# A change to a kernel

A Trainium2 kernel in Tile. Each change is traced through the code before it is run; then its result is given, and at the end why.

## The inputs

From the reference program:

~~~python
D_MODEL = 1024
BATCH = 1
SEQ = 128
DEPTH = 2
DEC_BATCH = 1
DEC_SEQ = 1024
PAST_LEN = 128
GRID_W = 64
EPS = 1e-6
ROPE_BASE = 10000.0
BLOCK = 128
NEG_INF = -1e30
D_RNN = 1024
RNN_BLOCKS = 8
RNN_BW = D_RNN // RNN_BLOCKS
CONV_W = 4
CONV_LEFT = (CONV_W - 1) // 2
LRU_C = 8.0
MLA_HEADS = 8
MLA_NOPE = 64
MLA_ROPE = 32
MLA_V = 64
Q_LORA = 384
KV_LORA = 256
MLA_WIDTH = MLA_HEADS * MLA_V
SWA_HEADS = 8
SWA_KV_HEADS = 2
SWA_GROUPS = SWA_HEADS // SWA_KV_HEADS
SWA_HD = 64
WINDOW = 128
SWA_WIDTH = SWA_HEADS * SWA_HD
N_BRANCH = 3
D_IN = (2 * D_RNN + Q_LORA + KV_LORA + MLA_ROPE + MLA_WIDTH
        + SWA_HEADS * SWA_HD + 2 * SWA_KV_HEADS * SWA_HD + SWA_WIDTH + N_BRANCH * D_MODEL)
kernel_name = "hybrid_flow_backbone_step"
~~~

The reference program's inputs, by name, type and shape:

~~~text
x_prompt: float32 [1, 128, 1024]
x_sample: float32 [1, 1024, 1024]
cache_mla_ckv: float32 [1, 2, 128, 256]
cache_mla_krope: float32 [1, 2, 128, 32]
cache_swa_k: float32 [1, 2, 128, 2, 64]
cache_swa_v: float32 [1, 2, 128, 2, 64]
state_rglru: float32 [1, 2, 2, 1024]
c: float32 [1, 1024]
c_ctx: float32 [1024]
w_mod: float32 [2, 1024, 3072]
b_mod: float32 [2, 3072]
g_norm: float32 [2, 1024]
w_in: float32 [2, 1024, 7584]
conv_w: float32 [2, 4, 1024]
conv_b: float32 [2, 1024]
lru_wa: float32 [2, 2, 8, 128, 128]
lru_ba: float32 [2, 2, 1024]
lru_wi: float32 [2, 2, 8, 128, 128]
lru_bi: float32 [2, 2, 1024]
lru_lam: float32 [2, 2, 1024]
mla_q_norm: float32 [2, 384]
mla_w_uq: float32 [2, 384, 768]
mla_kv_norm: float32 [2, 256]
mla_w_ukv: float32 [2, 256, 1024]
swa_sink: float32 [2, 8]
w_br_rnn: float32 [2, 1024, 1024]
w_br_mla: float32 [2, 512, 1024]
w_br_swa: float32 [2, 512, 1024]
w_out: float32 [2, 1024, 1024]
final_norm: float32 [1024]
~~~

## The kernel

This version passes the check below. Parts that the changes do not touch are left out, as marked.

~~~python
from contextlib import ExitStack
import numpy as np
import concourse.bass as bass
import concourse.tile as tile
from concourse import mybir
from concourse.masks import make_identity
F32 = mybir.dt.float32
F32R = mybir.dt.float32r
ACT = mybir.ActivationFunctionType
ALU = mybir.AluOpType
AX = mybir.AxisListType
PSUM = bass.MemoryType.PSUM
DRAM = bass.MemoryType.DRAM
P = 128
D = 1024
KT = 8
T = 1152
NL = 1024
NT = 9
CH = 384
NCH = 3
# ... lines 22 to 27 left out
R_QN, R_KN, R_SINK, R_N = 0, 384, 640, 648
# ... lines 29 to 35 left out
def _backbone(ctx, tc, nc, a, depth):
    def pool(name, bufs=1, side="left", space=None, stack=ctx):
        kw = {} if space is None else {"space": space}
        if space is None:
            kw["side"] = side
        return stack.enter_context(tc.tile_pool(name=name, bufs=bufs, reuse_waits="tile", **kw))
# ... lines 42 to 44 left out
    psd = pool("psd", bufs=2, space=PSUM)
    def f(x):
        return x.bitcast(F32)
    def split(hi, lo, src, hi_eng="act", lo_eng="dve"):
        if hi_eng == "act":
            nc.scalar.copy(out=hi, in_=src)
        elif hi_eng == "dve":
            nc.vector.tensor_copy(out=hi, in_=src)
        else:
            nc.gpsimd.tensor_copy(out=hi, in_=src)
        eng = nc.vector if lo_eng == "dve" else nc.gpsimd
        eng.tensor_tensor(out=lo, in0=src, in1=f(hi), op=ALU.subtract)
    def wload(src, nk, n, nm, lo_eng="pool", fp=None):
        raw = wp.tile([P, 8, P], F32, tag="wr", name=f"wr_{nm}")
        wq, t = (wp, "w") if fp is None else (fp, "f")
        hi = wq.tile([P, 8, P], F32R, tag=t + "h", name=f"wh_{nm}")
        lo = wq.tile([P, 8, P], F32R, tag=t + "l", name=f"wl_{nm}")
        def view(t):
            return t.rearrange("p k n -> p (k n)")[:, 0:nk * n].rearrange("p (k n) -> p k n", k=nk)
        raw, hi, lo = view(raw), view(hi), view(lo)
        nc.sync.dma_start(out=raw, in_=src)
        split(hi, lo, raw, "act", lo_eng)
        return hi, lo
# ... lines 68 to 74 left out
    ident = base.tile([P, P], F32, name="ident")
    make_identity(nc, ident)
    ident_r = base.tile([P, P], F32R, name="ident_r")
# ... lines 78 to 90 left out
    mask = base.tile([P, 2, P], F32R, name="mask")
# ... lines 92 to 103 left out
    def prepare(l, fp=None):
        sv = base.tile([P, V_N], F32, tag="sv", name=f"sv{l}", bufs=2)
# ... lines 106 to 111 left out
        def unit(c, q):
            def setup():
                st["w"] = wload(a["w_mod"][l, c, q], 2, 512, f"wm{l}_{c}_{q}", "dve" if fp is None and q % 2 else "pool", fp)
                return st["w"]
            def piece(w):
                wh, wl = w
                if q == 0:
                    st["ps"] = psd.tile([P, 512], F32, tag="d", name=f"mod{l}_{c}")
                ps = st["ps"]
                for k in range(2):
                    kk = 2 * q + k
# ... lines 123 to 133 left out
                nc.vector.tensor_tensor(
                    out=mo[:, :, 0:2], in0=mo[:, :, 0:2],
                    in1=sv[:, V_BMOD + 4 * c:V_BMOD + 4 * c + 4].unsqueeze(2).to_broadcast([P, 4, 2]), op=ALU.add)
                nc.vector.tensor_tensor(out=mod[:, 4 * c:4 * c + 4], in0=mo[:, :, 0:2], in1=mo[:, :, 2:4], op=ALU.add)
                if c == 3:
                    nc.vector.scalar_tensor_tensor(
                        out=ga, in0=mod[:, 8:16, :], scalar=1.0,
                        in1=sv[:, V_G:V_G + 8].unsqueeze(2).to_broadcast([P, 8, 2]), op0=ALU.add, op1=ALU.mult)
            return setup, [piece]
        def decay():
            lam = sv[:, V_LAM:V_LAM + 16]
            na = base.tile([P, 16], F32, tag="sp", name=f"na{l}", bufs=6)
            nc.vector.scalar_tensor_tensor(out=na, in0=lam, scalar=-1.0, in1=lam, op0=ALU.mult, op1=ALU.min)
            ex = base.tile([P, 16], F32, tag="sp", name=f"ex{l}", bufs=6)
            nc.gpsimd.tensor_tensor(out=ex, in0=e_t, in1=na, op=ALU.pow)
            den = base.tile([P, 16], F32, tag="sp", name=f"den{l}", bufs=6)
            nc.vector.tensor_scalar(out=den, in0=ex, scalar1=2.0, scalar2=None, op0=ALU.add)
            nc.vector.reciprocal(out=den, in_=den)
            s = base.tile([P, 16], F32, tag="sp", name=f"s{l}", bufs=6)
            nc.vector.tensor_tensor(out=s, in0=ex, in1=den, op=ALU.mult)
            s2 = base.tile([P, 16], F32, tag="sp", name=f"s2{l}", bufs=6)
            nc.vector.tensor_tensor(out=s2, in0=s, in1=s, op=ALU.mult)
            acc = base.tile([P, 16], F32, tag="sp", name=f"acc{l}", bufs=6)
            nc.vector.memset(acc, 1.0 / 17.0)
            for n in (15, 13, 11, 9, 7, 5, 3, 1):
                nc.vector.tensor_tensor(out=acc, in0=acc, in1=s2, op=ALU.mult)
                nc.vector.tensor_scalar(out=acc, in0=acc, scalar1=1.0 / n, scalar2=None, op0=ALU.add)
            nc.vector.tensor_tensor(out=acc, in0=acc, in1=s, op=ALU.mult)
            ng = base.tile([P, 16], F32, tag="sp", name=f"ng{l}", bufs=6)
            nc.vector.tensor_scalar(out=ng, in0=lam, scalar1=-4.0, scalar2=0.0, op0=ALU.mult, op1=ALU.max)
# ... lines 164 to 169 stand in the diff
        return ((0, NL - 2 * CH, 0), (NL - 2 * CH, CH, 1))
    def rstd_of(sp, pp, ptag, xt, nm):
        acc = sp.tile([P, CH], F32, tag="ssa", name=f"ssa{nm}")
        for k in range(KT):
            if k == 0:
                nc.scalar.activation(out=acc, in_=xt[:, 0], func=ACT.Square)
                continue
            sq = sp.tile([P, CH], F32, tag="sq", name=f"sq{nm}_{k}", bufs=2)
            nc.scalar.activation(out=sq, in_=xt[:, k], func=ACT.Square)
            nc.vector.tensor_tensor(out=acc, in0=acc, in1=sq, op=ALU.add)
        ps = pp.tile([P, 512], F32, tag=ptag, name=f"ss{nm}")
        r3 = sp.tile([P, 3], F32, tag="r3", name=f"r3{nm}", bufs=2)
        for i in range(3):
            nc.tensor.matmul(ps[:, i:i + 1], acc[:, i * P:(i + 1) * P], ones[:, 0:1], start=True, stop=True)
        nc.vector.tensor_scalar(out=r3, in0=ps[:, 0:3], scalar1=1.0 / D, scalar2=EPS, op0=ALU.mult, op1=ALU.add)
        nc.gpsimd.tensor_tensor(out=r3, in0=r3, in1=mhalf.to_broadcast([P, 3]), op=ALU.pow)
        dg = sp.tile([P, 3, P], F32, tag="dg", name=f"dg{nm}")
        for i in range(3):
            nc.vector.tensor_scalar(out=dg[:, i], in0=ident, scalar1=r3[:, i:i + 1], scalar2=None, op0=ALU.mult)
        ps = pp.tile([P, 512], F32, tag=ptag, name=f"rb{nm}")
        for i in range(3):
            nc.tensor.matmul(ps[:, i * P:(i + 1) * P], ones, dg[:, i], start=True, stop=True)
        rs = sp.tile([P, CH], F32, tag="rs", name=f"rs{nm}")
        nc.scalar.copy(out=rs, in_=ps[:, 0:CH])
        return rs
    def make_h(sp, pp, ptag, hp, xt, c, L, nm):
        rs = rstd_of(sp, pp, ptag, xt, nm)
        hh = hp.tile([P, KT, CH], F32R, tag=f"h{c}", name=f"hh{nm}")
        hl = hp.tile([P, KT, CH], F32R, tag=f"l{c}", name=f"hl{nm}")
        for k in range(KT):
            ht = sp.tile([P, CH], F32, tag="ht", name=f"ht{nm}_{k}", bufs=2)
            nc.vector.tensor_tensor(out=ht, in0=xt[:, k], in1=rs, op=ALU.mult)
# ... lines 202 to 207 left out
    for setup, pieces in mod_units:
# ... lines 209 to 213 left out
    with tc.tile_pool(name="init", bufs=2, reuse_waits="tile") as sp:
# ... lines 215 to 218 left out
    for l in range(depth):
        sv = L["sv"]
# ... lines 221 to 223 left out
        gs_d = dr.tile([P, 4, T], F32, name=f"gs{l}")
        sg_d = [dr.tile([P, T], F32, name=f"sg{l}_{m}") for m in range(24)]
        u_d = [dr.tile([P, T], F32, name=f"u{l}_{m}") for m in range(8)]
# ... lines 227 to 229 left out
        qs_d = dr.tile([NT, P, 512], F32, name=f"qs{l}")
        kv_d = dr.tile([NT, P, 256], F32, name=f"kv{l}")
        ym_d = [dr.tile([P, T], F32, name=f"ym{l}_{m}") for m in range(4)]
        ys_d = dr.tile([P, 4, T], F32, name=f"ys{l}")
# ... lines 234 to 238 left out
        def in_unit(tag, m, evac, fp=None):
            def setup():
                return wload(a["w_fm"][l, m], KT, P, f"in{l}_{m}", fp=fp)
            def piece(c, w):
                wh, wl = w
                ps = psr.tile([P, 512], F32, tag=tag, name=f"in{l}_{m}_{c}")
                mm3(ps[:, 0:CH], [((wh[:, k], wl[:, k]), hchunk(k, c)) for k in range(KT)])
                evac(c, ps[:, 0:CH])
            return setup, [lambda w, c=c: piece(c, w) for c in range(NCH)]
        with ExitStack() as rst:
# ... lines 249 to 340 left out
                def setup():
                    wh = tp.tile([P, KT, 384], F32R, tag="twh", name=f"twh{l}_{gi}")
                    wl = tp.tile([P, KT, 384], F32R, tag="twl", name=f"twl{l}_{gi}")
                    for q in range(4):
                        raw = wp.tile([P, 8, P], F32, tag="wr", name=f"twr{l}_{gi}_{q}")
                        raw = raw.rearrange("p a b -> p (a b)")[:, 0:2 * n].rearrange("p (k n) -> p k n", k=2)
                        nc.sync.dma_start(out=raw, in_=a["w_tm"][l, :, 2 * q:2 * q + 2, off:off + n])
                        split(wh[:, 2 * q:2 * q + 2, 0:n], wl[:, 2 * q:2 * q + 2, 0:n], raw, "act", "pool")
                    return wh, wl
                def piece(t, w):
                    wh, wl = w
                    ps = psr.tile([P, 512], F32, tag="b", name=f"tm{l}_{gi}_{t}")
                    mm3(ps[:, 0:n], [(htok(k, t), (wh[:, k, 0:n], wl[:, k, 0:n])) for k in range(KT)])
                    evac(t, ps[:, 0:n])
                return setup, [lambda w, t=t: piece(t, w) for t in range(NT)]
            def rms_row(ps, n, off, out, nm):
                ss = ep.tile([P, 1], F32, tag="ss", name=f"ss{nm}")
# ... lines 358 to 375 left out
            def rope_rows(ps, nb, t, ct, st, out, nm):
                b3 = ps.rearrange("p (b e) -> p b e", e=64)
                o3 = out.rearrange("p (b e) -> p b e", e=64)
                tmp = ep.tile([P, 256], F32, tag="rt", name=f"rt{nm}")
# ... lines 380 to 398 left out
            def ev_kv(t, ps):
                o = ep.tile([P, 384], F32, tag="eo", name=f"okv{l}_{t}")
                if t < 8:
                    rope_rows(ps[:, 0:128], 2, t, 0, 1, o[:, 0:128], f"k{l}_{t}")
                    nc.scalar.copy(out=o[:, 128:256], in_=ps[:, 128:256])
                else:
                    nc.scalar.copy(out=o[:, 0:256], in_=ps)
                    nc.sync.dma_start(out=a["o_k"][l], in_=o[:, 0:128])
                    nc.sync.dma_start(out=a["o_v"][l], in_=o[:, 128:256])
                nc.sync.dma_start(out=kv_d[t], in_=o[:, 0:256])
            def ev_silu(dst):
                def go(c, ps):
# ... lines 411 to 413 left out
                    nc.sync.dma_start(out=dst[:, c * CH:(c + 1) * CH], in_=o)
                return go
            def ev_sig(dst):
                def go(c, ps):
                    o = ep.tile([P, 384], F32, tag="eo", name="osg")
                    nc.scalar.activation(out=o, in_=ps, func=ACT.Sigmoid)
                    nc.sync.dma_start(out=dst[:, c * CH:(c + 1) * CH], in_=o)
                return go
            tms = (ev_cq, ev_ck, ev_qs(0), ev_qs(1), ev_kv)
            Ln, mod_units, decay = prepare(l + 1, fp) if l + 1 < depth else (None, [], None)
            if decay:
                decay()
            fill = []
            for i in range(5):
                fill.append(tm_unit(i, tms[i]))
                if i < 4:
                    fill.append(in_unit("b", 16 + i, ev_silu(gm_d[i]), fp))
                    fill.append(in_unit("b", 20 + i, ev_silu(gs_d[:, i]), fp))
# ... lines 432 to 447 stand in the diff
                for ft in range(8):
                    for i in range(18):
                        next(R)
                        for _ in range(RF[i]):
                            next(F, None)
                for _ in F:
                    pass
# ... lines 455 to 479 stand in the diff
            yp = pool(f"yrp{l}", stack=mst)
            sp = pool(f"yrs{l}", bufs=3, stack=mst)
            ps6 = pool(f"ps6{l}", bufs=4, space=PSUM, stack=mst)
            ys = []
            for k in range(8):
                raw = sp.tile([P, T], F32, tag="yraw", name=f"yraw{l}_{k}", bufs=2)
                nc.sync.dma_start(out=raw, in_=yr_d[k])
                yh = yp.tile([P, T], F32R, tag=f"yh{k}", name=f"yh{l}_{k}")
# ... lines 488 to 494 stand in the diff
            nc.sync.dma_start(out=krt, in_=a["rope_k"])
            cqh = mp.tile([P, 3, T], F32R, name=f"cqh{l}")
            cql = mp.tile([P, 3, T], F32R, name=f"cql{l}")
            ckh = mp.tile([P, 2, 1280], F32R, name=f"ckh{l}")
            ckl = mp.tile([P, 2, 1280], F32R, name=f"ckl{l}")
            def tr_group(n, dst_h, dst_l, srcs, nm):
                ps = psd.tile([P, 512], F32, tag="d", name=f"tr{nm}")
                for i, s in enumerate(srcs):
                    nc.tensor.transpose(ps[:, i * P:(i + 1) * P], s, ident)
                w = len(srcs) * P
                nc.scalar.copy(out=dst_h, in_=ps[:, 0:w])
                nc.vector.tensor_tensor(out=dst_l, in0=ps[:, 0:w], in1=f(dst_h), op=ALU.subtract)
            for g0 in range(0, NT, 3):
                raws = []
                for t in range(g0, g0 + 3):
                    r = mprep.tile([P, 384], F32, tag="rcq", name=f"rcq{l}_{t}", bufs=3)
                    nc.sync.dma_start(out=r, in_=cq_d[t])
                    raws.append(r)
# ... lines 513 to 515 left out
            for g0 in range(0, 10, 2):
                raws = []
                for t in range(g0, g0 + 2):
                    r = mprep.tile([P, 384], F32, tag="rcq", name=f"rck{l}_{t}", bufs=3)
                    src = ck_d[t] if t < 8 else (a["c_ckv"][l] if t == 8 else ck_d[8])
                    nc.sync.dma_start(out=r[:, 0:256], in_=src)
                    raws.append(r)
# ... lines 523 to 538 left out
            KK = []
            for d in range(3):
                KK.append((mp.tile([P, 1280], F32R, name=f"kh{l}_{d}"), mp.tile([P, 1280], F32R, name=f"kl{l}_{d}")))
            for g0 in range(0, 10, 2):
# ... lines 543 to 545 left out
                cs = slice(g0 * P, (g0 + 2) * P)
                for d in range(3):
                    rs = slice(64, 128) if d == 0 else slice(0, 64)
# ... lines 549 to 563 left out
            def gen_k(p):
                wh, wl = wload(a["w_uk"][l, p], 2, P, f"uk{l}_{p}")
                def piece(c0, c1):
                    ps = psd.tile([P, 512], F32, tag="d", name=f"k{l}_{p}_{c0}")
                    n = c1 - c0
                    mm3(ps[:, 0:n], [((wh[:, k], wl[:, k]), (ckh[:, k, c0:c1], ckl[:, k, c0:c1])) for k in range(2)])
                    for d in range(2):
                        rs = slice(64 * d, 64 * d + 64)
                        kh, kl = kk_of(2 * p + d)
                        nc.scalar.copy(out=kh[rs, c0:c1], in_=ps[rs, 0:n])
                        nc.vector.tensor_tensor(out=kl[rs, c0:c1], in0=ps[rs, 0:n], in1=f(kh[rs, c0:c1]), op=ALU.subtract)
# ... lines 575 to 580 left out
                def piece(c):
                    cs = slice(c * CH, (c + 1) * CH)
                    ps = psd.tile([P, 512], F32, tag="d", name=f"q{l}_{h}_{c}")
                    mm3(ps[:, 0:CH], [((wh[:, k], wl[:, k]), (cqh[:, k, cs], cql[:, k, cs])) for k in range(3)])
                    qf = mq.tile([P, CH], F32, tag="qf", name=f"qf{l}_{h}_{c}")
                    nc.vector.tensor_tensor(out=qf, in0=ps[:, 0:CH], in1=tab[:, h % 2, cs], op=ALU.mult)
                    split(qh[:, cs], ql[:, cs], qf, "act", "pool")
# ... lines 588 to 591 left out
                def piece(t):
                    ps = psd.tile([P, 512], F32, tag="d", name=f"v{l}_{g}_{t}")
                    cs = slice(t * P, (t + 1) * P)
                    mm3(ps[:, 0:256], [((ckh[:, k, cs], ckl[:, k, cs]), (wh[:, k], wl[:, k])) for k in range(2)])
                    v = mq.tile([P, 4, P], F32R, tag="v", name=f"v{l}_{g}_{t}", bufs=11)
                    p4 = ps[:, 0:256].rearrange("p (h e) -> p h e", e=64)
                    for d in range(2):
                        ho = 64 * d
                        nc.scalar.copy(out=v[:, d::2, ho:ho + 64], in_=p4[:, d::2, :])
                    for d in range(2):
                        ho, lo = 64 * d, 64 * (1 - d)
                        nc.vector.tensor_tensor(out=v[:, d::2, lo:lo + 64], in0=p4[:, d::2, :],
                                                in1=f(v[:, d::2, ho:ho + 64]), op=ALU.subtract)
                    st["V", g][t] = v
# ... lines 606 to 611 left out
                    pts.append(mq.tile([P, P], F32, tag="pc", name=f"pc{l}_{h}"))
# ... lines 613 to 617 left out
                mxs = [mq.tile([P, 8], F32, tag="mx", name=f"mx{l}_{h}_{pr}_{i}", bufs=6) for i in range(3)]
# ... lines 619 to 658 left out
            def attend_pieces(u):
                h, pr = u
                V = st["V", h // 4]
                pts = st.pop(("p", u))
                n = 384 if pr == 3 else 256
                nm = f"{l}_{h}_{pr}"
                cs = slice(pr * 256, pr * 256 + n)
                d = h % 2
                rs, ro = slice(64 * d, 64 * d + 64), slice(64 - 64 * d, 128 - 64 * d)
                parts = {}
                def tr(j):
                    ps = psd.tile([P, 512], F32, tag="d", name=f"pt{nm}_{j}")
                    w = 0
                    for k in (2 * j, 2 * j + 1):
                        for q in range(2):
                            if k < 9:
                                nc.tensor.transpose(ps[:, w:w + P], pts[q][:, k * P:(k + 1) * P], ident)
                                w += P
                    if j == 4 and pr == 3:
                        nc.tensor.transpose(ps[:, w:w + P], pts[2], ident)
                        w += P
                    ph = mq.tile([P, 512], F32R, tag="ph", name=f"ph{nm}_{j}", bufs=4)
                    pl = mq.tile([P, 512], F32R, tag="pl", name=f"pl{nm}_{j}", bufs=4)
                    nc.scalar.copy(out=ph[:, 0:w], in_=ps[:, 0:w])
                    nc.vector.tensor_tensor(out=pl[:, 0:w], in0=ps[:, 0:w], in1=f(ph[:, 0:w]), op=ALU.subtract)
                    parts[j] = (ph, pl)
                def pv(j):
                    if j == 0:
                        parts["O"] = pso.tile([P, 512], F32, tag="o", name=f"o{nm}")
                    O = parts["O"]
# ... lines 689 to 698 left out
                    tmp = mq.tile([P, CH], F32, tag="ot", name=f"ot{nm}", bufs=1)
                    gt = mq.tile([P, CH], F32, tag="gt", name=f"gt{nm}")
                    nc.sync.dma_start(out=gt[rs, 0:n], in_=gm_d[h // 2][rs, cs])
                    nc.scalar.copy(out=tmp[rs, 0:n], in_=O[ro, 0:n])
                    yt = mq.tile([P, CH], F32, tag="y", name=f"y{nm}", bufs=1)
                    nc.vector.tensor_tensor(out=yt[rs, 0:n], in0=O[rs, 0:n], in1=tmp[rs, 0:n], op=ALU.add)
                    nc.gpsimd.tensor_tensor(out=yt[rs, 0:n], in0=yt[rs, 0:n], in1=gt[rs, 0:n], op=ALU.mult)
                    nc.sync.dma_start(out=ym_d[h // 2][rs, cs], in_=yt[rs, 0:n])
                return [lambda j=j: tr(j) for j in range(5)], [lambda j=j: pv(j) for j in range(5)]
            units = [(h, pr) for h in range(8) for pr in range(4)]
            with tc.manual_schedule(engines={mybir.EngineType.PE}):
                for pc in gen_k(0) + gen_q(0) + gen_v(0):
                    pc()
                for pc in soft_pieces(units[0])[0]:
                    pc()
                extra, tail = [], []
                for i, u in enumerate(units):
                    h, pr = u
                    S, C = soft_pieces(units[i + 1]) if i + 1 < len(units) else ([], [])
                    if pr == 0 and h < 7:
                        q = gen_q(h + 1)
                        k = gen_k((h + 1) // 2) if h % 2 else []
                        extra = [[q[j]] + k[j:j + 1] for j in range(3)]
                    E = extra.pop(0) if extra else []
                    E = C + E
                    W = gen_v(1) if u == (3, 3) else []
                    Tp, Vp = attend_pieces(u)
                    order = (S[0:2] + tail[0:1] + S[2:3] + tail[1:2] + Tp[0:1] + S[3:4] + Tp[1:2] + S[4:5] + Vp[0:1] + W[0:2] +
                             Tp[2:3] + S[5:6] + Vp[1:2] + W[2:4] + Tp[3:4] + E[0:1] + Vp[2:3] + W[4:6] + E[1:2] + Tp[4:5] + E[2:])
                    tail = Vp[3:]
                    if W or i + 1 == len(units):
                        order += tail + W[6:]
                        tail = []
                    for pc in order:
# ... lines 733 to 884 stand in the diff
        UH = [hp.tile([P, KT, CH], F32R, tag=f"h{c}", name=f"uh{l}_{c}") for c in range(NCH)]
        UL = [hp.tile([P, KT, CH], F32R, tag=f"l{c}", name=f"ul{l}_{c}") for c in range(NCH)]
        ps6 = pool(f"psf{l}", bufs=6, space=PSUM, stack=fst)
        with ExitStack() as wst:
            ysp = pool(f"ysp{l}", stack=wst)
            sp = pool(f"sws{l}", bufs=3, stack=wst)
            ysw = []
            for k in range(4):
                raw = sp.tile([P, T], F32, tag="yraw", name=f"ysraw{l}_{k}", bufs=2)
                nc.sync.dma_start(out=raw, in_=ys_d[:, k, :])
                yh = ysp.tile([P, T], F32R, name=f"ysh{l}_{k}")
                yl = ysp.tile([P, T], F32R, name=f"ysl{l}_{k}")
                split(yh, yl, raw, "act", "pool")
# ... lines 898 to 904 stand in the diff
        fp = pool(f"fp{l}", stack=fst)
        H2 = [None] * NCH
        for chunks in ((0, 1), (2,)):
            xn = {c: fp.tile([P, KT, CH], F32, tag="xn", name=f"xn{l}_{c}", bufs=2) for c in chunks}
            for m in range(KT):
                wh, wl = wload(a["w_out"][l, m], KT, P, f"wo{l}_{m}_{chunks[0]}")
                for c in chunks:
                    cs = slice(c * CH, (c + 1) * CH)
                    xo = fp.tile([P, CH], F32, tag="xo", name=f"xo{l}_{m}_{c}", bufs=3)
                    nc.sync.dma_start(out=xo, in_=xsrc[:, m, cs])
                    ps = ps6.tile([P, 512], F32, tag="f", name=f"wo{l}_{m}_{c}")
                    mm3(ps[:, 0:CH], [((wh[:, k], wl[:, k]), (UH[c][:, k], UL[c][:, k])) for k in range(KT)])
                    for s0, s1, w in segs(c):
                        nc.vector.scalar_tensor_tensor(out=xn[c][:, m, s0:s1], in0=ps[:, s0:s1],
                                                       scalar=L["mod"][:, 16 + m, w:w + 1], in1=xo[:, s0:s1],
                                                       op0=ALU.mult, op1=ALU.add)
                    if not last:
                        nc.sync.dma_start(out=xdr[:, m, cs], in_=xn[c][:, m])
            for c in chunks:
                if not last:
                    H2[c] = make_h(fp, ps6, "f", hp, xn[c], c, Ln, f"h{l}_{c}")
                else:
                    rs = rstd_of(fp, ps6, "f", xn[c], f"y{c}")
                    for k in range(KT):
                        nc.vector.scalar_tensor_tensor(out=xn[c][:, k], in0=xn[c][:, k], scalar=fn[:, k:k + 1], in1=rs,
                                                       op0=ALU.mult, op1=ALU.mult)
                        nc.sync.dma_start(out=a["o_y"][:, k, c * CH:(c + 1) * CH], in_=xn[c][:, k])
# ... lines 932 to 935 left out
        L = Ln
    nc.sync.dma_start(out=a["o_rg"], in_=rg)
def _tables():
    def tables(rot):
        rows = NL // 64
# ... lines 941 to 950 left out
    cs, ss = tables(64)
# ... lines 952 to 965 left out
    mask = np.stack([lowm, upm], axis=1)
# ... lines 967 to 980 left out
        lead, kk, n = w.shape[:-2], w.shape[-2] // P, w.shape[-1] // P
# ... lines 982 to 1006 left out
    sv = np.zeros((dep, P, V_N), np.float32)
# ... lines 1008 to 1014 left out
    rows = np.concatenate([i["mla_q_norm"], i["mla_kv_norm"], i["swa_sink"]], axis=1)
# ... lines 1016 to 1046 left out
~~~

## The check

Each version is built for the chip and then run in the instruction-level simulator with its race detector on. The run must end, and the outputs must be finite and agree with the reference within bounds. A version can fail by a data race, a semaphore race, a deadlock, NaN or inf, wrong values, a read of memory that it has not written, or a refusal by the build. The simulator fills memory that was never written with NaN and refuses most reads of bytes that still belong to an earlier tile. Tile gives a tile its slot at its first write; tiles of one tag take their slots in the order in which the code first writes them, while other ready work may be reordered; a deadlock over slots is found when the kernel is built.

## Change 1, to the kernel above

~~~diff
--- before.py
+++ after.py
@@ -164,6 +164,16 @@
             nc.vector.scalar_tensor_tensor(out=s4, in0=acc, scalar=8.0, in1=ng, op0=ALU.mult, op1=ALU.add)
             nc.vector.tensor_scalar(out=m8, in0=s4, scalar1=-2.0, scalar2=None, op0=ALU.mult)
         return {"sv": sv, "mod": mod, "ga": ga, "s4": s4, "m8": m8}, [unit(c, q) for c in range(6) for q in range(4)], decay
+    def stream(units):
+        w = units[0][0]()
+        for i, (_, pieces) in enumerate(units):
+            nxt = None
+            for j, pc in enumerate(pieces):
+                if j == 0 and i + 1 < len(units):
+                    nxt = units[i + 1][0]()
+                pc(w)
+                yield
+            w = nxt
     def segs(c):
         if c < 2:
             return ((0, CH, 0),)
@@ -432,16 +442,6 @@
             for m in range(24):
                 fill.append(in_unit("b", 24 + m, ev_sig(sg_d[m]), fp))
                 fill += mod_units[m:m + 1]
-            def stream(units):
-                w = units[0][0]()
-                for i, (_, pieces) in enumerate(units):
-                    nxt = None
-                    for j, pc in enumerate(pieces):
-                        if j == 0 and i + 1 < len(units):
-                            nxt = units[i + 1][0]()
-                        pc(w)
-                        yield
-                    w = nxt
             F = stream(fill)
             R = stream([u for ft in range(8) for u in rnn_units(ft)])
             with tc.manual_schedule(engines={mybir.EngineType.PE}):
@@ -455,25 +455,38 @@
                 for _ in R:
                     pass
         hst.close()
-        def merge(pp, tag, sp, name, nk, wsrc, ys, br, first, store):
-            for m in range(8):
-                wh, wl = wload(wsrc[m], nk, P, f"{name}{l}_{m}")
-                for c in range(NCH):
+        def merge(pp, tag, sp, name, nk, wsrc, ys, br, first, whole, store):
+            def unit(m):
+                r = {}
+                def setup():
+                    return wload(wsrc[m], nk, P, f"{name}{l}_{m}")
+                def load(tag, src, c):
+                    if not whole:
+                        t = sp.tile([P, CH], F32, tag=tag, name=f"{tag}{name}{l}_{m}_{c}")
+                        nc.sync.dma_start(out=t, in_=src[:, c * CH:(c + 1) * CH])
+                        return t
+                    if c == 0:
+                        r[tag] = sp.tile([P, T], F32, tag=tag, name=f"{tag}{name}{l}_{m}", bufs=2)
+                        nc.sync.dma_start(out=r[tag], in_=src)
+                    return r[tag][:, c * CH:(c + 1) * CH]
+                def piece(c, w):
+                    wh, wl = w
                     cs = slice(c * CH, (c + 1) * CH)
-                    sg = sp.tile([P, CH], F32, tag="msg", name=f"msg{name}{l}_{m}_{c}")
-                    nc.sync.dma_start(out=sg, in_=sg_d[8 * br + m][:, cs])
-                    uo = None
-                    if not first:
-                        uo = sp.tile([P, CH], F32, tag="muo", name=f"muo{name}{l}_{m}_{c}")
-                        nc.sync.dma_start(out=uo, in_=u_d[m][:, cs])
+                    sg = load("msg", sg_d[8 * br + m], c)
+                    uo = None if first else load("muo", u_d[m], c)
                     ps = pp.tile([P, 512], F32, tag=tag, name=f"mg{name}{l}_{m}_{c}")
                     mm3(ps[:, 0:CH], [((wh[:, k], wl[:, k]), (ys[k][0][:, cs], ys[k][1][:, cs])) for k in range(nk)])
                     nc.vector.tensor_tensor(out=sg, in0=ps[:, 0:CH], in1=sg, op=ALU.mult)
                     if not first:
                         nc.gpsimd.tensor_tensor(out=sg, in0=sg, in1=uo, op=ALU.add)
-                    store(m, c, cs, sg)
-        def store_u(m, c, cs, sg):
-            nc.sync.dma_start(out=u_d[m][:, cs], in_=sg)
+                    if store is not None:
+                        store(m, c, cs, sg)
+                    elif not whole:
+                        nc.sync.dma_start(out=u_d[m][:, cs], in_=sg)
+                    elif c == NCH - 1:
+                        nc.sync.dma_start(out=u_d[m], in_=r["msg"])
+                return setup, [lambda w, c=c: piece(c, w) for c in range(NCH)]
+            return stream([unit(m) for m in range(8)])
         with ExitStack() as ast:
             mp = pool(f"mla{l}", side="right", stack=ast)
             mst = ExitStack()
@@ -488,7 +501,8 @@
                 yl = yp.tile([P, T], F32R, tag=f"yl{k}", name=f"yl{l}_{k}")
                 split(yh, yl, raw, "act", "dve")
                 ys.append((yh, yl))
-            merge(ps6, "b", sp, "rnn", 8, a["w_br_rnn"][l], ys, 0, True, store_u)
+            for _ in merge(ps6, "b", sp, "rnn", 8, a["w_br_rnn"][l], ys, 0, True, False, None):
+                pass
             pst = ExitStack()
             mprep = pool(f"mprep{l}", bufs=2, side="right", stack=pst)
             krt = mprep.tile([P, 8, 2, 32], F32, name=f"krt{l}", bufs=1)
@@ -733,152 +747,195 @@
                         pc()
         with ExitStack() as sst:
             ymp = pool(f"ymp{l}", side="right", stack=sst)
-            sp = pool(f"mgs{l}", bufs=3, side="right", stack=sst)
-            with ExitStack() as qst:
-                swp = pool(f"swa{l}", stack=qst)
-                sq = pool(f"swaq{l}", bufs=2, stack=qst)
-                psw = pool(f"psw{l}", bufs=1, space=PSUM, stack=qst)
-                QT = [swp.tile([P, T], F32R, name=f"qt{l}_{h}") for h in range(8)]
-                KH = [swp.tile([P, 1280], F32R, name=f"skh{l}_{g}") for g in range(2)]
-                KL = [swp.tile([P, 1280], F32R, name=f"skl{l}_{g}") for g in range(2)]
-                VV = swp.tile([P, 10, 2, P], F32R, name=f"sv{l}")
-                snk = swp.tile([P, 8], F32, name=f"snk{l}")
-                nc.sync.dma_start(out=snk, in_=a["rows"][l][:, R_SINK:R_SINK + 8])
-                for t in range(10):
-                    kk = sq.tile([P, 2, 2, 64], F32, tag="kk", name=f"kk{l}_{t}")
-                    vv = sq.tile([P, 2, 64], F32, tag="vv", name=f"vv{l}_{t}")
-                    if t == 8:
-                        ks, vs = a["c_k"][l], a["c_v"][l]
+            sp = pool(f"mgs{l}", bufs=2, side="right", stack=sst)
+            swp = pool(f"swa{l}", stack=sst)
+            sq = pool(f"swaq{l}", bufs=2, stack=sst)
+            psw = pool(f"psw{l}", bufs=1, space=PSUM, stack=sst)
+            KH = [swp.tile([P, 1280], F32R, name=f"skh{l}_{g}") for g in range(2)]
+            KL = [swp.tile([P, 1280], F32R, name=f"skl{l}_{g}") for g in range(2)]
+            VV = swp.tile([P, 10, 2, P], F32R, name=f"sv{l}")
+            snk = swp.tile([P, 8], F32, name=f"snk{l}")
+            qt, soft = {}, {}
+            def kv_src(t):
+                if t == 8:
+                    return a["c_k"][l], a["c_v"][l]
+                s = kv_d[min(t, 8)]
+                return s[:, 0:P], s[:, P:2 * P]
+            def q_load(t):
+                qr = sq.tile([P, 8, 2, 64], F32, tag="qr", name=f"qr{l}_{t}")
+                for i in range(2):
+                    nc.sync.dma_start(out=qr[:, :, i, :], in_=qs_d[t].rearrange("p (h e) -> p h e", e=64))
+                qt["raw", t] = qr
+            def k_load(t0):
+                kk = sq.tile([P, 2, 2, 2, 64], F32, tag="kk", name=f"kk{l}_{t0}")
+                for t in (t0, t0 + 1):
+                    for i in range(2):
+                        nc.sync.dma_start(out=kk[:, t - t0, :, i, :], in_=kv_src(t)[0].rearrange("p (g e) -> p g e", g=2))
+                qt["k", t0] = kk
+            def v_load():
+                vr = sq.tile([P, 10, P], F32, tag="vr", name=f"vr{l}", bufs=1)
+                nc.sync.dma_start(out=vr[:, 0:8], in_=kv_d[0:8].rearrange("t p e -> p t e")[:, :, P:2 * P])
+                for t in (8, 9):
+                    nc.sync.dma_start(out=vr[:, t], in_=kv_src(t)[1])
+                for g in range(2):
+                    nc.scalar.copy(out=VV[:, :, g, 64 * g:64 * g + 64], in_=vr[:, :, 64 * g:64 * g + 64])
+                for g in range(2):
+                    nc.vector.tensor_tensor(out=VV[:, :, g, 64 - 64 * g:128 - 64 * g], in0=vr[:, :, 64 * g:64 * g + 64],
+                                            in1=f(VV[:, :, g, 64 * g:64 * g + 64]), op=ALU.subtract)
+            def k_prep(t0):
+                kk = qt.pop(("k", t0))
+                ps = psd.tile([P, 512], F32, tag="d", name=f"skt{l}_{t0}")
+                for g in range(2):
+                    for i in range(2):
+                        o = (2 * g + i) * P
+                        nc.tensor.transpose(ps[:, o:o + P], kk[:, i, g].rearrange("p a e -> p (a e)"), ident)
+                cs = slice(t0 * P, (t0 + 2) * P)
+                for g in range(2):
+                    nc.scalar.copy(out=KH[g][:, cs], in_=ps[:, 256 * g:256 * g + 256])
+                for g in range(2):
+                    nc.vector.tensor_tensor(out=KL[g][0:64, cs], in0=ps[0:64, 256 * g:256 * g + 256], in1=f(KH[g][0:64, cs]),
+                                            op=ALU.subtract)
+            def q_prep(t, g):
+                qr = qt["raw", t]
+                q = sq.tile([P, 512], F32R, tag="qt", name=f"qt{l}_{t}_{g}", bufs=5)
+                ps = psd.tile([P, 512], F32, tag="d", name=f"sqt{l}_{t}_{g}")
+                for i in range(4):
+                    nc.tensor.transpose(ps[:, i * P:(i + 1) * P], qr[:, 4 * g + i].rearrange("p a e -> p (a e)"), ident)
+                nc.scalar.copy(out=q, in_=ps)
+                nc.vector.tensor_tensor(out=q[64:128], in0=ps[64:128], in1=f(q[64:128]), op=ALU.subtract)
+                qt[t, g] = q
+            def blocks_of(n):
+                return [b for b in (n - 1, n, n + 1) if 0 <= b < 8] + [8] if n < 8 else [9]
+            def s_soft(n, g):
+                blocks = blocks_of(n)
+                w = len(blocks) * P
+                mx = sq.tile([P, 4, 4], F32, tag="mx", name=f"smx{l}_{n}_{g}", bufs=4)
+                pts = []
+                soft[n, g] = pts
+                runs = []
+                for i, b in enumerate(blocks):
+                    if runs and runs[-1][1] + runs[-1][2] == b:
+                        runs[-1][2] += 1
                     else:
-                        s = kv_d[t if t < 8 else 8]
-                        ks, vs = s[:, 0:128], s[:, 128:256]
-                    nc.sync.dma_start(out=kk[:, :, 0, :], in_=ks.rearrange("p (g e) -> p g e", g=2))
-                    nc.sync.dma_start(out=vv, in_=vs.rearrange("p (g e) -> p g e", g=2))
-                    nc.gpsimd.tensor_copy(out=kk[:, :, 1, :], in_=kk[:, :, 0, :])
-                    for g in range(2):
-                        ps = psd.tile([P, 512], F32, tag="d", name=f"skt{l}_{t}_{g}")
-                        nc.tensor.transpose(ps[:, 0:P], kk[:, g].rearrange("p a e -> p (a e)"), ident)
-                        cs = slice(t * P, (t + 1) * P)
-                        nc.scalar.copy(out=KH[g][:, cs], in_=ps[:, 0:P])
-                        nc.vector.tensor_tensor(out=KL[g][0:64, cs], in0=ps[0:64, 0:P], in1=f(KH[g][0:64, cs]), op=ALU.subtract)
-                        ho, lo = 64 * g, 64 - 64 * g
-                        nc.scalar.copy(out=VV[:, t, g, ho:ho + 64], in_=vv[:, g])
-                        nc.vector.tensor_tensor(out=VV[:, t, g, lo:lo + 64], in0=vv[:, g], in1=f(VV[:, t, g, ho:ho + 64]), op=ALU.subtract)
-                for t in range(NT):
-                    qr = sq.tile([P, 8, 2, 64], F32, tag="qr", name=f"qr{l}_{t}", bufs=1)
-                    nc.sync.dma_start(out=qr[:, :, 0, :], in_=qs_d[t].rearrange("p (h e) -> p h e", e=64))
-                    nc.gpsimd.tensor_copy(out=qr[:, :, 1, :], in_=qr[:, :, 0, :])
-                    for h0 in range(0, 8, 4):
-                        ps = psd.tile([P, 512], F32, tag="d", name=f"sqt{l}_{t}_{h0}")
+                        runs.append([i, b, 1])
+                def head(j):
+                    h = 4 * g + j
+                    S = psw.tile([P, 512], F32, tag="s", name=f"ss{l}_{n}_{h}", bufs=3)
+                    q = qt[n, g][:, j * P:(j + 1) * P]
+                    for i, b, cnt in runs:
+                        o = S[:, i * P:(i + cnt) * P]
+                        ks = slice(b * P, (b + cnt) * P)
+                        msk = [(ii, blocks[ii]) for ii in range(i, i + cnt)
+                               if n < 8 and blocks[ii] < 8 and abs(blocks[ii] - n) == 1]
+                        nc.tensor.matmul(o, q, KH[g][:, ks], start=True, stop=False)
+                        nc.tensor.matmul(o, q[0:64], KL[g][0:64, ks], start=False, stop=not msk)
+                        for z, (ii, bb) in enumerate(msk):
+                            nc.tensor.matmul(S[:, ii * P:(ii + 1) * P], ident_r, mask[:, 0 if bb == n - 1 else 1, :],
+                                             start=False, stop=z == len(msk) - 1)
+                    nc.vector.tensor_reduce(out=mx[:, 0, j:j + 1], in_=S[:, 0:w], axis=AX.X, op=ALU.max)
+                    nc.vector.tensor_scalar(out=mx[:, 0, j:j + 1], in0=mx[:, 0, j:j + 1], scalar1=snk[:, h:h + 1],
+                                            scalar2=-1.0, op0=ALU.max, op1=ALU.mult)
+                    pt = sq.tile([P, 512], F32, tag="pt", name=f"spt{l}_{n}_{h}", bufs=12)
+                    nc.scalar.activation(out=pt[:, 0:w], in_=S[:, 0:w], func=ACT.Exp, bias=mx[:, 0, j:j + 1],
+                                         accum_out=mx[:, 1, j:j + 1])
+                    pts.append(pt)
+                    if j == 3:
+                        nc.vector.tensor_tensor(out=mx[:, 2], in0=snk[:, 4 * g:4 * g + 4], in1=mx[:, 0], op=ALU.add)
+                        nc.scalar.activation(out=mx[:, 2], in_=mx[:, 2], func=ACT.Exp)
+                        nc.vector.tensor_tensor(out=mx[:, 1], in0=mx[:, 1], in1=mx[:, 2], op=ALU.add)
+                        nc.vector.reciprocal(out=mx[:, 3], in_=mx[:, 1])
                         for i in range(4):
-                            nc.tensor.transpose(ps[:, i * P:(i + 1) * P], qr[:, h0 + i].rearrange("p a e -> p (a e)"), ident)
-                        cs = slice(t * P, (t + 1) * P)
-                        for i in range(4):
-                            q = QT[h0 + i]
-                            pv = ps[:, i * P:(i + 1) * P]
-                            nc.scalar.copy(out=q[:, cs], in_=pv)
-                            nc.vector.tensor_tensor(out=q[64:128, cs], in0=pv[64:128], in1=f(q[64:128, cs]), op=ALU.subtract)
-                def blocks_of(n):
-                    return [b for b in (n - 1, n, n + 1) if 0 <= b < 8] + [8] if n < 8 else [9]
-                sst2 = {}
-                def s_soft(n, g):
-                    blocks = blocks_of(n)
-                    w = len(blocks) * P
-                    mx = sq.tile([P, 4, 4], F32, tag="mx", name=f"smx{l}_{n}_{g}", bufs=4)
-                    pts = []
-                    sst2[n, g] = pts
-                    runs = []
-                    for i, b in enumerate(blocks):
-                        if runs and runs[-1][1] + runs[-1][2] == b:
-                            runs[-1][2] += 1
-                        else:
-                            runs.append([i, b, 1])
-                    def head(j):
-                        h = 4 * g + j
-                        S = psw.tile([P, 512], F32, tag="s", name=f"ss{l}_{n}_{h}", bufs=3)
-                        q = QT[h][:, n * P:(n + 1) * P]
-                        for i, b, cnt in runs:
-                            o = S[:, i * P:(i + cnt) * P]
-                            ks = slice(b * P, (b + cnt) * P)
-                            msk = [(ii, blocks[ii]) for ii in range(i, i + cnt)
-                                   if n < 8 and blocks[ii] < 8 and abs(blocks[ii] - n) == 1]
-                            nc.tensor.matmul(o, q, KH[g][:, ks], start=True, stop=False)
-                            nc.tensor.matmul(o, q[0:64], KL[g][0:64, ks], start=False, stop=not msk)
-                            for z, (ii, bb) in enumerate(msk):
-                                nc.tensor.matmul(S[:, ii * P:(ii + 1) * P], ident_r, mask[:, 0 if bb == n - 1 else 1, :],
-                                                 start=False, stop=z == len(msk) - 1)
-                        nc.vector.tensor_reduce(out=mx[:, 0, j:j + 1], in_=S[:, 0:w], axis=AX.X, op=ALU.max)
-                        nc.vector.tensor_scalar(out=mx[:, 0, j:j + 1], in0=mx[:, 0, j:j + 1], scalar1=snk[:, h:h + 1],
-                                                scalar2=-1.0, op0=ALU.max, op1=ALU.mult)
-                        pt = sq.tile([P, 512], F32, tag="pt", name=f"spt{l}_{n}_{h}", bufs=9)
-                        nc.scalar.activation(out=pt[:, 0:w], in_=S[:, 0:w], func=ACT.Exp, bias=mx[:, 0, j:j + 1],
-                                             accum_out=mx[:, 1, j:j + 1])
-                        pts.append(pt)
-                        if j == 3:
-                            nc.vector.tensor_tensor(out=mx[:, 2], in0=snk[:, 4 * g:4 * g + 4], in1=mx[:, 0], op=ALU.add)
-                            nc.scalar.activation(out=mx[:, 2], in_=mx[:, 2], func=ACT.Exp)
-                            nc.vector.tensor_tensor(out=mx[:, 1], in0=mx[:, 1], in1=mx[:, 2], op=ALU.add)
-                            nc.vector.reciprocal(out=mx[:, 3], in_=mx[:, 1])
-                            for i in range(4):
-                                nc.gpsimd.tensor_scalar(out=pts[i][:, 0:w], in0=pts[i][:, 0:w], scalar1=mx[:, 3, i:i + 1],
-                                                        scalar2=1.0, op0=ALU.mult, op1=ALU.mult)
-                    return [lambda j=j: head(j) for j in range(4)]
-                def s_attend(n, g):
-                    blocks = blocks_of(n)
-                    nb = len(blocks)
-                    pts = sst2.pop((n, g))
-                    if g == 0:
-                        gt = sq.tile([P, 4, P], F32, tag="gt", name=f"sgt{l}_{n}")
-                        nc.sync.dma_start(out=gt, in_=gs_d[:, :, n * P:(n + 1) * P])
-                        yt = sq.tile([P, 4, P], F32, tag="yt", name=f"syt{l}_{n}")
-                        sst2["y", n] = (gt, yt)
-                    gt, yt = sst2["y", n]
-                    parts = {}
-                    def tr(i):
-                        ps = psd.tile([P, 512], F32, tag="d", name=f"spt{l}_{n}_{g}_{i}")
-                        for j in range(4):
-                            nc.tensor.transpose(ps[:, j * P:(j + 1) * P], pts[j][:, i * P:(i + 1) * P], ident)
-                        ph = sq.tile([P, 512], F32R, tag="ph", name=f"sph{l}_{n}_{g}_{i}", bufs=4)
-                        pl = sq.tile([P, 512], F32R, tag="pl", name=f"spl{l}_{n}_{g}_{i}", bufs=4)
-                        split(ph, pl, ps, "act", "dve")
-                        parts[i] = (ph, pl)
-                    def pv(i):
-                        if i == 0:
-                            parts["O"] = psw.tile([P, 512], F32, tag="o", name=f"so{l}_{n}_{g}", bufs=1)
-                        O = parts["O"]
-                        ph, pl = parts[i]
-                        nc.tensor.matmul(O, VV[:, blocks[i], g], ph, start=i == 0, stop=False)
-                        nc.tensor.matmul(O, VV[:, blocks[i], g], pl, start=False, stop=i == nb - 1)
-                        if i < nb - 1:
-                            return
-                        rs, ro = slice(64 * g, 64 * g + 64), slice(64 - 64 * g, 128 - 64 * g)
-                        tmp = sq.tile([P, 512], F32, tag="ot", name=f"sot{l}_{n}_{g}", bufs=1)
-                        nc.scalar.copy(out=tmp[rs], in_=O[ro])
-                        nc.vector.tensor_tensor(out=yt[rs].rearrange("p a b -> p (a b)"), in0=O[rs], in1=tmp[rs], op=ALU.add)
-                        if g == 1:
-                            nc.gpsimd.tensor_tensor(out=yt, in0=yt, in1=gt, op=ALU.mult)
-                            nc.sync.dma_start(out=ys_d[:, :, n * P:(n + 1) * P], in_=yt)
-                    return [lambda i=i: tr(i) for i in range(nb)], [lambda i=i: pv(i) for i in range(nb)]
-                su = [(n, g) for n in range(NT) for g in range(2)]
-                with tc.manual_schedule(engines={mybir.EngineType.PE}):
-                    for pc in s_soft(*su[0]):
+                            nc.gpsimd.tensor_scalar(out=pts[i][:, 0:w], in0=pts[i][:, 0:w], scalar1=mx[:, 3, i:i + 1],
+                                                    scalar2=1.0, op0=ALU.mult, op1=ALU.mult)
+                return [lambda j=j: head(j) for j in range(4)]
+            def s_attend(n, g):
+                blocks = blocks_of(n)
+                nb = len(blocks)
+                pts = soft.pop((n, g))
+                if g == 0:
+                    gt = sq.tile([P, 4, P], F32, tag="gt", name=f"sgt{l}_{n}")
+                    nc.sync.dma_start(out=gt, in_=gs_d[:, :, n * P:(n + 1) * P])
+                    yt = sq.tile([P, 4, P], F32, tag="yt", name=f"syt{l}_{n}")
+                    soft["y", n] = (gt, yt)
+                gt, yt = soft["y", n]
+                parts = {}
+                def tr(i):
+                    ps = psd.tile([P, 512], F32, tag="d", name=f"spt{l}_{n}_{g}_{i}")
+                    for j in range(4):
+                        nc.tensor.transpose(ps[:, j * P:(j + 1) * P], pts[j][:, i * P:(i + 1) * P], ident)
+                    ph = sq.tile([P, 512], F32R, tag="ph", name=f"sph{l}_{n}_{g}_{i}", bufs=4)
+                    pl = sq.tile([P, 512], F32R, tag="pl", name=f"spl{l}_{n}_{g}_{i}", bufs=4)
+                    split(ph, pl, ps, "act", "dve")
+                    parts[i] = (ph, pl)
+                def pv(i):
+                    if i == 0:
+                        parts["O"] = psw.tile([P, 512], F32, tag="o", name=f"so{l}_{n}_{g}", bufs=1)
+                    O = parts["O"]
+                    ph, pl = parts[i]
+                    nc.tensor.matmul(O, VV[:, blocks[i], g], ph, start=i == 0, stop=False)
+                    nc.tensor.matmul(O, VV[:, blocks[i], g], pl, start=False, stop=i == nb - 1)
+                    if i < nb - 1:
+                        return
+                    rs, ro = slice(64 * g, 64 * g + 64), slice(64 - 64 * g, 128 - 64 * g)
+                    tmp = sq.tile([P, 512], F32, tag="ot", name=f"sot{l}_{n}_{g}", bufs=1)
+                    nc.scalar.copy(out=tmp[rs], in_=O[ro])
+                    nc.vector.tensor_tensor(out=yt[rs].rearrange("p a b -> p (a b)"), in0=O[rs], in1=tmp[rs], op=ALU.add)
+                    if g == 1:
+                        nc.gpsimd.tensor_tensor(out=yt, in0=yt, in1=gt, op=ALU.mult)
+                        nc.sync.dma_start(out=ys_d[:, :, n * P:(n + 1) * P], in_=yt)
+                return [lambda i=i: tr(i) for i in range(nb)], [lambda i=i: pv(i) for i in range(nb)]
+            nc.sync.dma_start(out=snk, in_=a["rows"][l][:, R_SINK:R_SINK + 8])
+            k_load(0)
+            q_load(0)
+            k_load(2)
+            q_load(1)
+            ym = []
+            for k in range(4):
+                raw = sp.tile([P, T], F32, tag="yraw", name=f"ymraw{l}_{k}", bufs=1)
+                nc.sync.dma_start(out=raw, in_=ym_d[k])
+                yh = ymp.tile([P, T], F32R, name=f"ymh{l}_{k}")
+                yl = ymp.tile([P, T], F32R, name=f"yml{l}_{k}")
+                split(yh, yl, raw, "act", "pool" if k % 2 else "dve")
+                ym.append((yh, yl))
+            M = merge(psw, "m", sp, "mla", 4, a["w_br_mla"][l], ym, 1, False, True, None)
+            def mg(n):
+                for _ in range(n):
+                    next(M, None)
+            su = [(n, g) for n in range(NT) for g in range(2)]
+            with tc.manual_schedule(engines={mybir.EngineType.PE}):
+                k_prep(0)
+                q_prep(0, 0)
+                k_prep(2)
+                k_load(4)
+                q_prep(0, 1)
+                k_load(6)
+                for pc in s_soft(0, 0):
+                    pc()
+                k_prep(4)
+                k_load(8)
+                q_prep(1, 0)
+                mg(2)
+                k_prep(6)
+                v_load()
+                k_prep(8)
+                mg(1)
+                for pc in s_soft(0, 1):
+                    pc()
+                q_prep(1, 1)
+                mg(1)
+                for i, (n, g) in enumerate(su):
+                    S = s_soft(*su[i + 2]) if i + 2 < len(su) else []
+                    Tp, Vp = s_attend(n, g)
+                    Qp = [lambda z=su[i + 4]: q_prep(*z)] if i + 4 < len(su) else []
+                    if Qp and g == 0:
+                        q_load(su[i + 4][0])
+                    m1 = [lambda: mg(1)]
+                    m2 = [lambda i=i: mg(2 if i >= 12 else 1 if i % 4 == 0 else 0)]
+                    order = (Tp[0:1] + S[0:1] + Tp[1:2] + S[1:2] + Vp[0:1] + Tp[2:3] + m1 + Vp[1:2] + S[2:3] +
+                             Tp[3:4] + Vp[2:3] + Qp + S[3:4] + m2 + Vp[3:])
+                    for pc in order:
                         pc()
-                    for i, u in enumerate(su):
-                        S = s_soft(*su[i + 1]) if i + 1 < len(su) else []
-                        Tp, Vp = s_attend(*u)
-                        order = Tp[0:2] + S[0:1] + Vp[0:1] + Tp[2:3] + S[1:2] + Vp[1:2] + Tp[3:4] + S[2:3] + Vp[2:3] + S[3:4] + Vp[3:]
-                        for pc in order:
-                            pc()
-                ym = []
-                for k in range(4):
-                    raw = sp.tile([P, T], F32, tag="yraw", name=f"ymraw{l}_{k}", bufs=1)
-                    nc.sync.dma_start(out=raw, in_=ym_d[k])
-                    yh = ymp.tile([P, T], F32R, name=f"ymh{l}_{k}")
-                    yl = ymp.tile([P, T], F32R, name=f"yml{l}_{k}")
-                    split(yh, yl, raw, "act", "pool")
-                    ym.append((yh, yl))
-                pm = pool(f"psm{l}", bufs=2, space=PSUM, stack=qst)
-                merge(pm, "m", sp, "mla", 4, a["w_br_mla"][l], ym, 1, False, store_u)
+                mg(24)
         fst = ExitStack()
         hst = ExitStack()
         hp = pool(f"hp{l + 1}", side="right", stack=hst)
@@ -898,7 +955,8 @@
                 ysw.append((yh, yl))
             def keep_u(m, c, cs, sg):
                 split(UH[c][:, m], UL[c][:, m], sg, "act", "dve")
-            merge(ps6, "f", sp, "swa", 4, a["w_br_swa"][l], ysw, 2, False, keep_u)
+            for _ in merge(ps6, "f", sp, "swa", 4, a["w_br_swa"][l], ysw, 2, False, True, keep_u):
+                pass
         last = l + 1 == depth
         if not last:
             xdr = dr.tile([P, KT, T], F32, name=f"x{l + 1}")
~~~

### Trace

1. Inventory, in diff order.
 - `stream` moves up to the backbone body.
 - `merge` becomes a generator of 8 units of 3 pieces. It gains `whole`, which uses `[P, T]` tiles for tags `msg` and `muo` with `bufs=2`.
 - The rnn merge is drained with `whole=False`.
 - The SWA block: `QT` goes away and `qt` (5 slots) comes in. `qr` has 2 slots, `kk` holds two blocks, `vr` is new, `pt` has 12 slots, and `m` is one bank in `psw`. K prep, V load, Q prep and MLA merge pieces are interleaved under the manual PE order.
 - The swa merge is drained with `whole=True` and `keep_u`.

2. `stream`. The body is unchanged and uses only its argument. Its old users, `F = stream(fill)` and the `R = stream(...)` below it, still find the name. The first `next` runs `units[0][0]()`, and each first piece calls the next setup. The last unit leaves `nxt = None`, which nobody reads. Nothing breaks here.

3. `merge`, first trip, mla, m=0. `load("msg", sg_d[8], 0)` allocates `r["msg"]` and fills all 1152 columns; `muo` likewise from `u_d[0]`. Are c=1 and c=2 given the same tile? `return r[tag][:, c * CH:(c + 1) * CH]` gives columns 384:768 and 768:1152, and `r` belongs to one unit. At c=2, `nc.sync.dma_start(out=u_d[m], in_=r["msg"])` stores after three in-place products and adds. The read of `u_d[0]` was issued at c=0, earlier in the code, so Tile orders the write behind it. At m=2 the slot of m=0 is wanted, and its last user, that store, is already in the code. For swa, `store` is not None, so `keep_u` receives each slice. For rnn, `not whole` keeps the per-chunk store. The inner parameter `tag` hides the bank tag only inside `load`; `pp.tile(..., tag=tag)` sits in `piece`. Sound.

4. Space. In the SWA block `QT` frees 8·4608 = 36864 B. Added: qr 4096, kk 2048, vr 5120, qt 10240, pt 6144, and msg with muo 18432 − 9216 = 9216. `vv` frees 1024. The sum is 35840 added, so the net is −1024 B. In the swa merge stage, msg and muo grow by 9216 B: 73728 (UH, UL) + 36864 (ysp) + 27648 (sws) = 138240 B. The old SWA block alone held about 170 KB beside the same outer pools, so this fits. PSUM is psd 2 + s 3 + o 1 + m 1 = 7 banks, against 8 before.

5. K load layout. `kk[:, t - t0, :, i, :]` has shape [P, 2, 64], matching `rearrange("p (g e) -> p g e", g=2)`. `k_prep` transposes `kk[:, i, g]` into column `(2 * g + i) * P`, and `KH[g][:, cs]` takes `ps[:, 256g:256g+256]`, so block t0+i lands at column (t0+i)·128. `cs = slice(t0 * P, (t0 + 2) * P)` gives 0:256 for t0=0, 256:512 for t0=2 and 1024:1280 for t0=8. The `kk` slots: load 4 follows prep 0, load 6 follows prep 2, load 8 follows prep 4. No slot cycle.

6. Who writes the KH columns that each head reads, and before the read? The prologue under the manual PE order is:
 `k_prep(0)`, `q_prep(0, 0)`, `k_prep(2)`, `k_load(4)`, `q_prep(0, 1)`, `k_load(6)`, then `for pc in s_soft(0, 0): pc()`.
 For n=0, `blocks_of` returns `[b for b in (n - 1, n, n + 1) if 0 <= b < 8] + [8]` = [0, 1, 8]. The runs are [0, 0, 2] and [2, 8, 1]. The first run reads `KH[0][:, 0:256]`, written by `k_prep(0)`. The second has `ks = slice(8 * P, 9 * P)` = 1024:1152 and issues `nc.tensor.matmul(o, q, KH[g][:, ks], start=True, stop=False)`, then the same columns of `KL[0][0:64]`.

7. Is there any other writer of KH[0] columns 1024:1152 before that point? The only lines writing KH and KL are in `k_prep`. Before `s_soft(0, 0)` only t0 = 0 and 2 have run, reaching column 511. `k_prep(8)` stands after `v_load()` and `k_prep(6)`; even `k_load(8)` comes after the heads. The old code ran `for t in range(10)` over all blocks before the first `s_soft`, so this exposure is new.

8. Can the scheduler rescue it by moving the write forward? PE is under `manual_schedule`, so its order is code order: the transposes of `k_prep(8)` come after the four heads. Tile's dependencies also follow code order, making the later copy into 1024:1280 wait for this earlier read (WAR). The read therefore precedes the write on every schedule.

9. What do those bytes hold? `KH` is a fresh tile of pool `swa0`, with its slot taken at `k_prep(0)`'s copy. The area on the left side most likely belonged to earlier rnn or mla tiles; otherwise it was never filled. Either way the new tile's columns 1024:1152 have no writer. All four heads of (0, 0) do this, and it occurs in layer 0.

10. Remaining places. `s_soft(0, 1)` follows `k_prep(8)`, so g=1 is covered. `VV` is fully written by `v_load` before the first `Vp`: g=0 fills 0:64 high and 64:128 low, g=1 the mirror. `kv_src(9)` yields `kv_d[8]`, and t=8 yields the cache.

11. `qr` and `qt` in the loop. i=0 loads q 2 into the slot of q 0, whose two preps are done. i=12 preps (8, 0) and i=13 preps (8, 1) from `q_load(8)`. At most three `qt` tiles are live of 5. `pt` holds su[i], su[i+1] and su[i+2] = 12, and i=1's first head needs a slot freed by i=0's transposes, already emitted. `mx` needs at most 2 of 4.

12. Merge pieces: 4 in the prologue, 18 from `m1`, 3 + 12 from `m2`, more than 24, and `next(M, None)` absorbs the excess. The `m` bank is freed by the DVE product, which waits only on a DMA and the matmuls. No cycle appears.

13. Weighing. The layout, slots and space hold. One certain fault stands: the block-8 keys are read by `s_soft(0, 0)` before `k_prep(8)` writes them. The check refuses most reads of bytes that still belong to an earlier tile; a virgin area, whose bytes hold the NaN fill, is a lesser possibility for reused SBUF. The forecast is a read of unwritten or stale memory, met at the first SWA head of layer 0.

Verdict before the run: it reads memory that it has not written, or goes out of bounds (chance of passing: 3 in 100).

### Result

The version read memory that it had not written, or went out of bounds.

~~~text
RuntimeError: Attempt to read data for sbuf tensor skh0_0_13382 (id: 1509) accessed memory that's potentially conflicting with
  - tab0_8966 (line 575, 
~~~

## Trying a fix

Steps 6 and 7 found this fault: `skh0_0` is `KH[0]`, whose block-8 columns 1024:1152 the first heads read unwritten. The message, cut inside its list, names `tab0_8966` as the tile whose bytes conflict. A repair has to run `k_prep(8)` before `s_soft(0, 0)`.

~~~diff
--- before.py
+++ after.py
@@ -888,5 +888,5 @@
             k_load(0)
             q_load(0)
-            k_load(2)
+            k_load(8)
             q_load(1)
             ym = []
@@ -906,5 +906,5 @@
                 k_prep(0)
                 q_prep(0, 0)
-                k_prep(2)
+                k_prep(8)
                 k_load(4)
                 q_prep(0, 1)
@@ -913,10 +913,10 @@
                     pc()
                 k_prep(4)
-                k_load(8)
+                k_load(2)
                 q_prep(1, 0)
                 mg(2)
                 k_prep(6)
                 v_load()
-                k_prep(8)
+                k_prep(2)
                 mg(1)
                 for pc in s_soft(0, 1):
~~~

Blocks 0, 1 and 8 are prepared before either group of n=0 reads them, and blocks 2 and 3 before the loop, where `s_soft(1, 0)` is the first reader of block 2. The `kk` loads run 0, 8, 4, 6, 2, each third one after the preparation that frees its slot. No tile grows and no bank is added. What remains is a fault hidden behind the first, in the interleaved merge or its left-out weight pool. Chance of passing: 88 in 100.

The patched version passed the check.

The run confirms that with blocks 8 and 9 prepared ahead of `s_soft(0, 0)` the whole check passes, so no later fault was hidden behind the first; the patched version was not run on a chip. The patch cures the fault. It gives up only the early place of blocks 2 and 3. Moving `s_soft(0, 0)` behind the old `k_prep(8)` would also mend it, with less interleaving.

## Why change 1 failed

The deciding rule is in the check's own terms and in the code: a tile's bytes must be written before their first read, and a write that stands later in the code is ordered behind that read. Before the change, `for t in range(10)` filled every block before the first `s_soft`, so the order in which blocks were prepared could not matter.

A chip would compute wrong values: the four heads of `s_soft(0, 0)` make their block-8 scores from leftover bytes instead of the cached keys (not run).

The trace in hindsight. The cause was reached before the run, and the patched version bears it out. Steps 6 to 8 decided it and hold. Recounted, the SWA space net is −1024 B, PSUM is 7 banks, and the merge pieces asked for before the closing `mg(24)` are 4 + 18 + 15 = 37 against 24. Step 9 left open what lay beneath; the message settles it as bytes of an earlier tile rather than virgin memory. The pool of `tab0` stands in left-out lines. Step 4's claim of fit also rested partly on unprinted pools.

To carry over. When an up-front fill loop is split into pieces interleaved with consumers, list the exact blocks the first consumer reads, including out-of-sequence ones such as the cache block, and check that each has its writer earlier in code order.
